# A change to a kernel

A Trainium2 kernel in Tile. Each change is traced through the code before it is run; then its result is given, and at the end why.

## The inputs

From the reference program:

~~~python
D_MODEL = 1024
BATCH = 1
SEQ = 256
DEPTH = 2
CHUNK = 64
Q_BLOCK = 128
ATT_HEADS = 8
ATT_HEAD_DIM = 64
ATT_WIDTH = ATT_HEADS * ATT_HEAD_DIM
IDX_HEADS = 8
IDX_DIM = 32
TOPK_MAX = 256
TOPK_FRACTION = 4
SSM_WIDTH = D_MODEL // 4
SSM_GROUP = 16
SSM_GROUPS = SSM_WIDTH // SSM_GROUP
SSM_STATE = 64
DT_MIN = 1e-3
DT_MAX = 1e-1
CONV_WIDTH = D_MODEL // 4
CONV_KSIZE = 31
MIX_WIDTH = ATT_WIDTH + SSM_WIDTH + CONV_WIDTH
D_FF = 2816
N_MOD = 9
NORM_EPS = 1e-6
IN_COLS = (ATT_WIDTH, ATT_HEAD_DIM, ATT_HEAD_DIM, IDX_HEADS * IDX_DIM, IDX_DIM, IDX_HEADS, SSM_WIDTH, 2 * CONV_WIDTH)
IN_WIDTH = sum(IN_COLS)
IN_SPLITS = tuple(int(s) for s in np.cumsum(IN_COLS)[:-1])
kernel_name = 'chunk_causal_hybrid_dsa_s5_conformer'
_first_inputs = setup_inputs
_narrow_inputs = setup_inputs
~~~

The reference program's inputs, by name, type and shape:

~~~text
x: float32 [1, 256, 1024]
c: float32 [1, 1024]
mod_w: float32 [2, 1024, 9216]
mod_b: float32 [2, 9216]
ffn1_norm: float32 [2, 1024]
ffn1_w_gu: float32 [2, 1024, 5632]
ffn1_w_down: float32 [2, 2816, 1024]
mix_norm: float32 [2, 1024]
w_in: float32 [2, 1024, 1704]
w_out: float32 [2, 1024, 1024]
att_out_norm: float32 [2, 512]
ssm_out_norm: float32 [2, 256]
conv_out_norm: float32 [2, 256]
ssm_a_re: float32 [2, 16, 64]
ssm_a_im: float32 [2, 16, 64]
ssm_log_dt: float32 [2, 16]
ssm_b_re: float32 [2, 16, 64, 16]
ssm_b_im: float32 [2, 16, 64, 16]
ssm_c_re: float32 [2, 16, 16, 64]
ssm_c_im: float32 [2, 16, 16, 64]
ssm_d: float32 [2, 16, 16]
ssm_w_glu: float32 [2, 256, 512]
conv_w_dw: float32 [2, 31, 256]
conv_b_dw: float32 [2, 256]
conv_ln_g: float32 [2, 256]
conv_ln_b: float32 [2, 256]
conv_w_pw: float32 [2, 256, 256]
ffn2_norm: float32 [2, 1024]
ffn2_w_gu: float32 [2, 1024, 5632]
ffn2_w_down: float32 [2, 2816, 1024]
final_norm: float32 [1024]
~~~

## The kernel

This version passes the check below. Parts that the changes do not touch are left out, as marked.

~~~python
import math
from contextlib import ExitStack
import concourse.bass as bass
import concourse.tile as tile
from concourse import mybir
from concourse._compat import with_exitstack
from concourse.masks import make_identity
F32 = mybir.dt.float32
F32R = mybir.dt.float32r
BF16 = mybir.dt.bfloat16
I32 = mybir.dt.int32
AF = mybir.ActivationFunctionType
ALU = mybir.AluOpType
PSUM = bass.MemoryType.PSUM
P = 128
D = 1024
KD = D // P
EPS = 1e-6
UN = 1024
RB = 4
HB = 5
SPILLED = (6, 7)
HOOK0 = {0: 2, 1: 1, 2: 1, 3: 1, 4: 1, 8: 1, 9: 9}
HOOK1 = {1: 1, 6: 1, 7: 9}
# ... lines 25 to 29 left out
G = 16
GC = 16
NCH = 32
TC = 8
TAPS = 31
class Stream:
    def __init__(self, nc, raw_p, hl_p):
        self.nc, self.raw_p, self.hl_p = nc, raw_p, hl_p
        self.units = []
# ... lines 39 to 44 stand in the diff
            u["raw"] = self.raw_p.tile([P, UN], F32, tag="raw", name="raw")
            u["load"](u["raw"])
            self.loaded += 1
    def prep_one(self):
        nc = self.nc
        self.load_upto(self.prepped + RB)
        u = self.units[self.prepped]
        raw = u["raw"]
        if u["kind"] == "w":
            n = u["n"]
            hi = self.hl_p.tile([P, UN], F32R, tag="hi", name="hi")
            lo = self.hl_p.tile([P, UN], F32R, tag="lo", name="lo")
# ... lines 57 to 62 stand in the diff
        self.prepped += 1
        self.load_upto(self.prepped + RB)
    def ahead(self):
        while self.prepped < len(self.units) and (
# ... lines 67 to 75 stand in the diff
    def done(self, n=1):
        self.used += n
        self.ahead()
@with_exitstack
def kernel_body(
    ctx: ExitStack,
    tc: tile.TileContext,
    x, c, mod_w, mod_b, ffn1_norm, ffn1_w_gu, ffn1_w_down, mix_norm, w_in, w_out,
    att_out_norm, ssm_out_norm, conv_out_norm, ssm_a_re, ssm_a_im, ssm_log_dt,
    ssm_b_re, ssm_b_im, ssm_c_re, ssm_c_im, ssm_d, ssm_w_glu, conv_w_dw, conv_b_dw,
    conv_ln_g, conv_ln_b, conv_w_pw, ffn2_norm, ffn2_w_gu, ffn2_w_down, final_norm,
    out,
):
    nc = tc.nc
    L = mod_w.shape[0]
    FF = ffn1_w_down.shape[1]
    NJ = FF // 256
    const = ctx.enter_context(tc.tile_pool(name="const", bufs=1))
    raw_p = ctx.enter_context(tc.tile_pool(name="raw", bufs=RB))
    hl_p = ctx.enter_context(tc.tile_pool(name="hl", bufs=HB))
    row_p = ctx.enter_context(tc.tile_pool(name="row", bufs=1))
    one_p = ctx.enter_context(tc.tile_pool(name="one", bufs=1))
    two_p = ctx.enter_context(tc.tile_pool(name="two", bufs=2))
    sm_p = ctx.enter_context(tc.tile_pool(name="sm", bufs=4))
# ... lines 100 to 109 stand in the diff
        return pool.tile([P, 512], F32, tag="b", name=nm)
    zid = const.tile([P, 240], F32, name="zid")
    nc.gpsimd.memset(zid, 0.0)
    ident = zid[:, :P]
    make_identity(nc, ident, nomemset=True)
# ... lines 115 to 118 left out
    dmask = const.tile([P, G], F32, name="dmask")
# ... lines 120 to 122 left out
    for i in range(1):
        bias_t.append(const.tile([P, 512], F32, name=f"bias{i}"))
        nc.gpsimd.memset(bias_t[i], 0.0)
    xt = []
    c_rows = s1([KD, P], F32, "c_rows")
    nc.sync.dma_start(c_rows, c.rearrange("o (k p) -> (o k) p", p=P))
    for t in range(2):
        xt.append(const.tile([P, D], F32, name=f"x{t}"))
# ... lines 131 to 137 left out
        ps = bank(ps_m, "ps_c")
# ... lines 139 to 143 left out
        for nm, v in (("b_dw", conv_b_dw), ("ln_g", conv_ln_g), ("ln_b", conv_ln_b)):
# ... lines 145 to 150 left out
        ps = bank(ps_m, "ps_ca")
# ... lines 152 to 154 left out
    def rsqrt_col(v):
# ... lines 156 to 158 left out
        nc.vector.tensor_scalar(y.bitcast(I32), v.bitcast(I32), -0.5, magic, op0=ALU.mult, op1=ALU.add)
        for _ in range(2):
# ... lines 161 to 163 left out
            nc.vector.scalar_tensor_tensor(a, y, v, y, op0=ALU.mult, op1=ALU.mult)
            nc.vector.scalar_tensor_tensor(b, a, -10.0 / 3.0 * s * s, a, op0=ALU.add, op1=ALU.mult)
            nc.vector.scalar_tensor_tensor(y2, b, 5.0 * s ** 4, y, op0=ALU.add, op1=ALU.mult)
            y = y2
            s = 8.0 / 3.0 * s ** 5
        return y
    def rms_col(parts, n, scale=1.0):
# ... lines 171 to 177 stand in the diff
            nc.vector.tensor_scalar(ms, ss[:, 0:1], ss[:, 1:2], EPS, op0=ALU.add, op1=ALU.add)
        else:
            nc.vector.tensor_scalar_add(ms, ss[:, 0:1], EPS)
        return rsqrt_col(ms)
    def split_T(ps, hi, lo):
        nc.scalar.activation(hi, ps, AF.Copy)
        nc.vector.tensor_sub(lo, ps, hi.bitcast(F32))
    xTh, xTl = {}, {}
    def new_xT(t):
        xTh[t] = one_p.tile([P, KD, P], F32R, tag=f"xTh{t}", name=f"xTh{t}")
        xTl[t] = one_p.tile([P, KD, P], F32R, tag=f"xTl{t}", name=f"xTl{t}")
    def adaln(t, a_row, b_row):
        xas = [s2([P, 512], "xa") for _ in range(2)]
        new_xT(t)
        rstd = rms_col([xt[t][:, :512], xt[t][:, 512:]], D)
        for h in range(2):
            cs = slice(512 * h, 512 * h + 512)
            nc.vector.tensor_mul(xas[h], xt[t][:, cs], a_row[:, cs])
        for h in range(2):
            cs = slice(512 * h, 512 * h + 512)
# ... lines 198 to 203 left out
    def mm3(ps, xh, xl, wh, wl, start, stop):
        nc.tensor.matmul(ps, xh, wh, start=start, stop=False)
        nc.tensor.matmul(ps, xh, wl, start=False, stop=False)
        nc.tensor.matmul(ps, xl, wh, start=False, stop=stop)
    def residual(t, ps, g_row):
        for h in range(2):
            cs = slice(512 * h, 512 * h + 512)
            y = s2([P, 512], "ytmp")
            nc.vector.tensor_mul(y, ps[h], g_row[:, cs])
            nc.vector.tensor_add(xt[t][:, cs], xt[t][:, cs], y)
    st = Stream(nc, raw_p, hl_p)
    rows = {}
    finished = []
    norms = [(ffn1_norm, 1), (mix_norm, 4), (ffn2_norm, 7)]
    def mod_units(l, m):
        res = []
        for half in range(2):
            s = {}
            c0 = m * D + 512 * half
            def use_fn(q, s=s, half=half, c0=c0):
                def use(raw):
                    if q == 0:
# ... lines 226 to 231 left out
                        if half == 0 and m not in SPILLED:
                            rows[(l, m)] = row_p.tile([P, D], F32, tag=("b", "a", "g")[m % 3], name=f"row{l}_{m}")
# ... lines 234 to 248 left out
                def load(raw):
                    nc.sync.dma_start(
                        raw.rearrange("p (k n) -> p k n", k=2),
                        mod_w[l, 256 * q:256 * q + 256, c0:c0 + 512].rearrange("(k p) n -> p k n", p=P))
# ... lines 253 to 256 left out
    def mod_flush():
        while finished:
            l, m, half, acc = finished.pop(0)
            kind = m % 3
            ps = bank(ps_m, "ps_mod")
            nc.tensor.matmul(ps, ones, acc, start=True, stop=True)
            if m in SPILLED:
                if half == 0:
                    spill[(l, m)] = tc.dram_tile([1, D], F32, name=f"spill{l}_{m}")
                r = s2([1, 512], "sprow")
                nc.scalar.activation(r, ps[0:1, :], AF.Copy)
                nc.scalar.dma_start(spill[(l, m)][:, 512 * half:512 * half + 512], r)
                continue
            r = rows[(l, m)][:, 512 * half:512 * half + 512]
            if kind == 0:
                nc.scalar.activation(r, ps, AF.Copy)
            elif kind == 1:
                nc.vector.scalar_tensor_tensor(r, ps, 1.0, r, op0=ALU.add, op1=ALU.mult)
            else:
                nc.scalar.activation(r, ps, AF.Copy, scale=1.0 if m == 5 else 0.5)
    def unspill(l):
        for m in SPILLED:
            rows[(l, m)] = row_p.tile([P, D], F32, tag=("b", "a", "g")[m % 3], name=f"row{l}_{m}")
            nc.sync.dma_start(rows[(l, m)], spill[(l, m)][0].partition_broadcast(P))
            if m % 3 == 1:
                for h in range(2):
                    nr = s2([P, 512], "nrow")
                    cs = slice(512 * h, 512 * h + 512)
                    nc.sync.dma_start(nr, norms[m // 3][0][l, cs].partition_broadcast(P))
                    nc.vector.scalar_tensor_tensor(rows[(l, m)][:, cs], rows[(l, m)][:, cs], 1.0, nr, op0=ALU.add, op1=ALU.mult)
    def gu_units(w, l, j):
        res = []
        for h in range(4):
            def load(raw, h=h):
                v = raw.rearrange("p (k n) -> p k n", k=2)
                for s in range(2):
                    nc.sync.dma_start(
                        v[:, :, 256 * s:256 * s + 256],
                        w[l, 256 * h:256 * h + 256, FF * s + 256 * j:FF * s + 256 * j + 256].rearrange(
                            "(k p) n -> p k n", p=P))
            res.append({"kind": "w", "n": UN, "load": load})
        return res
    def k_unit(w, l, k):
        def load(raw):
            nc.sync.dma_start(raw, w[l, P * k:P * k + P, :])
        return {"kind": "w", "n": UN, "load": load}
    def ffn_units(wg, wd, l):
        res = []
# ... lines 305 to 312 left out
    IN_N = {i: sum(n for _, n in IN_TILES[i]) for i in IN_TILES}
    def in_units(l):
        res = []
        for i in IN_ORDER:
            n = IN_N[i]
            per = 4 if n < 256 else 2
            for h in range(8 // per):
                def load(raw, i=i, n=n, per=per, h=h):
                    v = raw[:, :per * n].rearrange("p (k n) -> p k n", k=per)
                    o = 0
                    for c0, w_ in IN_TILES[i]:
                        nc.sync.dma_start(
                            v[:, :, o:o + w_],
                            w_in[l, P * per * h:P * per * (h + 1), c0:c0 + w_].rearrange("(k p) n -> p k n", p=P))
                        o += w_
# ... lines 328 to 339 stand in the diff
                q += 1
        return res
    def M(*lm):
        r = []
        for l, m in lm:
            if l < L:
                r += mod_units(l, m)
        return r
# ... lines 348 to 368 stand in the diff
            for t in range(2):
                s = s1([P, 256], F32, "silu")
                nc.scalar.activation(s, ps[t][:, :256], AF.Silu)
                h = s1([P, 256], F32, "h")
                nc.vector.tensor_mul(h, s, ps[t][:, 256:])
                hs.append(h)
            return hs
        def tr(j, hs):
            hT = []
            for t in range(2):
# ... lines 379 to 417 stand in the diff
        e = nc.gpsimd
        def T(nm, shape=None):
            return const.tile([P] + (shape or [NL]), F32, name="sp_" + nm)
        def B(nm, shape):
            n = math.prod(shape)
            if not pool8 or pool8[-1][1] + n > 2048:
                pool8.append([b8([P, 2048], "sp_tmp"), 0])
# ... lines 425 to 427 left out
            return v_ if len(shape) == 1 else v_.rearrange("p (d n) -> p d n", d=shape[0])
        pool8 = []
        ra = s1([NL, 2, P], F32, "sp_rows")
        for i, v in enumerate((ssm_a_re, ssm_a_im)):
# ... lines 432 to 436 left out
        ps = bank(ps_m, "ps_sp")
# ... lines 438 to 443 left out
        dar, th, mag = B("dar", [NL]), B("th", [NL]), B("mag", [NL])
# ... lines 445 to 464 left out
        nc.scalar.activation(hf, r, AF.Sin, scale=0.5)
# ... lines 466 to 526 left out
        ssm.update(cA=cA, cB=cB, oA=oA, oB=oB, er=er, ei=ei, m8=m8)
    SS = {}
    def ssm_layer(l):
        e = nc.gpsimd
        gs = slice(G * l, G * l + G)
        def T(nm, shape, dtype=F32):
            if nm in ("br", "bi", "CR", "CI", "Cm", "drow", "Dd", "Km", "et1", "et2"):
                return s2([P] + shape, nm) if nm in ("br", "bi") else s1([P] + shape, dtype, nm)
            if nm == "crr":
                return s2([P] + shape, nm)
            if nm in ("W", "wtmp"):
                return b8([P] + shape, nm)
            return one_p.tile([P] + shape, dtype, tag="sl_" + nm, name="sl_" + nm)
        br, bi = T("br", [G, GC]), T("bi", [G, GC])
        for h in range(2):
            nc.gpsimd.dma_start(br[64 * h:64 * h + 64], ssm_b_re[l].rearrange("g p j -> p g j"))
            nc.gpsimd.dma_start(bi[64 * h:64 * h + 64], ssm_b_im[l].rearrange("g p j -> p g j"))
        crr = T("crr", [2, 2, P])
        for i, v in enumerate((ssm_c_re, ssm_c_im)):
            for h in range(2):
                nc.gpsimd.dma_start(crr[:, i, :, 64 * h:64 * h + 64],
# ... lines 548 to 559 stand in the diff
        nc.gpsimd.dma_start(nrm[:, 768:1024], conv_out_norm[l].partition_broadcast(P))
        ps = bank(ps_m, "ps_cT")
        for i in range(2):
            for o in range(2):
                nc.tensor.transpose(ps[:, 256 * i + 128 * o:256 * i + 128 * o + 128], crr[:, i, o, :], ident)
        CR, CI = T("CR", [G, GC]), T("CI", [G, GC])
        nc.scalar.activation(CR.rearrange("p g i -> p (g i)"), ps[:, 0:256], AF.Copy)
        nc.scalar.activation(CI.rearrange("p g i -> p (g i)"), ps[:, 256:512], AF.Copy)
        Cm = T("Cm", [G, GC])
        e.tensor_copy(Cm[0:64], CR[0:64])
        e.tensor_scalar_mul(Cm[64:128], CI[64:128], -1.0)
        W = T("W", [G, 8, GC])
        O = T("O", [G, 8, GC])
        tmp = T("wtmp", [G, 8, GC])
        def co(a):
            return a[:, :, gs].rearrange("p (d o) g -> p g d o", o=1).to_broadcast([P, G, 8, GC])
# ... lines 576 to 581 left out
        Ec, Es = T("Ec", [G, NCH]), T("Es", [G, NCH])
# ... lines 583 to 600 left out
        D8 = T("D8", [G, NCH])
# ... lines 602 to 612 left out
        R = T("R", [G, P])
# ... lines 614 to 618 left out
        ps = bank(ps_m, "ps_K")
# ... lines 620 to 624 left out
        for ct in range(2):
            for a in range(4):
                e.tensor_copy(wrp[:, 4 * ct:4 * ct + 4, 32 * a:32 * a + 32],
                              wrow[:, 256 * a + 128 * ct:256 * a + 128 * ct + 128].rearrange("b (c q) -> b q c", q=4))
        ps = bank(ps_m, "ps_wc")
        for i in range(8):
            nc.tensor.transpose(ps[:, 8 * i:8 * i + 8], wrp[:, i, :], ident[:8, :8])
        wcol = s1([P, 64], F32, "wcol")
        nc.scalar.activation(wcol, ps[:, :64], AF.Copy)
        W4 = T("W4", [64, 32])
        e.tensor_mul(W4, mask32.rearrange("p (o c) -> p o c", o=1).to_broadcast([P, 64, 32]),
                     wcol.rearrange("p (n o) -> p n o", o=1).to_broadcast([P, 64, 32]))
        Tp = T("Tp", [8, G, GC])
        for q in range(4):
            ps = bank(ps_m, "ps_T")
            for i in range(2):
                s = 16 * (7 - (2 * q + i))
                nc.tensor.matmul(ps[:, 256 * i:256 * i + 256], zid[:, s:s + P], Km.rearrange("p g i -> p (g i)"),
# ... lines 643 to 650 stand in the diff
        kT = one_p.tile([P, 256], F32, tag="kT", name="kT")
        kiT = one_p.tile([P, 256], F32, tag="kiT", name="kiT")
        qiT = s2([P, 2, 2, P], "qiT")
        qT = [s2([P, 4, P], "qT") for _ in range(2)]
        uT = one_p.tile([P, 2, 288], F32, tag="uT", name="uT")
        UU = b8([P, UW * 8], "UU")
        Ub = UU[0:NCH, :2048].rearrange("c (a n) -> c a n", a=8)
        def merge(t, piece, k0, nk, pool):
            pt = bank(pool, "ps_mg")
            for k in range(nk):
                nc.tensor.transpose(pt[:, P * k:P * k + P], piece[:, P * k:P * k + P], ident)
            split_T(pt[:, :P * nk], xTh[t][:, k0:k0 + nk, :].rearrange("p k n -> p (k n)"),
# ... lines 663 to 684 stand in the diff
                nc.scalar.activation(qi, ps[t][:, 256:512], AF.Copy)
                pt = bank(ps_m, "ps_qiT")
                for k in range(2):
                    nc.tensor.transpose(pt[:, P * k:P * k + P], qi[:, P * k:P * k + P], ident)
                nc.scalar.activation(qiT[:, t].rearrange("p k n -> p (k n)"), pt[:, :256], AF.Copy)
        def t2_part(ps):
            for t in range(2):
                kk = s1([P, 2, 64], F32, "kk")
                kid = s1([P, 4, 32], F32, "kid")
                nc.scalar.activation(kk, ps[t][:, 0:64].rearrange("p (o n) -> p o n", o=1).to_broadcast([P, 2, 64]), AF.Copy)
                nc.vector.tensor_copy(kid, ps[t][:, 128:160].rearrange("p (o n) -> p o n", o=1).to_broadcast([P, 4, 32]))
                nc.scalar.activation(vsb[:, t, :], ps[t][:, 64:128], AF.Copy)
                nc.vector.tensor_scalar_mul(wis[:, t, :], ps[t][:, 160:168], 8 ** -0.5)
                pt = bank(ps_m, "ps_kT")
                nc.tensor.transpose(pt[:, 0:P], kk.rearrange("p o n -> p (o n)"), ident)
                nc.tensor.transpose(pt[:, P:2 * P], kid.rearrange("p o n -> p (o n)"), ident)
                nc.scalar.activation(kT[:, P * t:P * t + P], pt[:, 0:P], AF.Copy)
# ... lines 702 to 710 stand in the diff
                    nc.tensor.transpose(pt[:, P * k:P * k + P], u2[:, P * k:P * k + P], ident)
                nc.scalar.activation(uT[:, :, 30 + P * t:30 + P * t + P],
                                     pt[:, :256].rearrange("p (k n) -> p k n", k=2), AF.Copy, scale=0.5)
        def t1_part(ps):
            for t in range(2):
                q = s2([P, 512], "qsb")
                nc.scalar.activation(q, ps[t], AF.Copy)
                pt = bank(ps_m, "ps_qT")
                for k in range(4):
                    nc.tensor.transpose(pt[:, P * k:P * k + P], q[:, P * k:P * k + P], ident)
                nc.vector.tensor_copy(qT[t].rearrange("p k n -> p (k n)"), pt)
        maskb = {}
        pieces = []
        def att_index(t):
            nk = P * (t + 1)
            idx = s1([P, 256], F32, "idx")
            for b in range(4):
                ps = bank(ps_a, "ps_idx")
                for i in range(2):
                    nc.tensor.matmul(ps[:, nk * i:nk * i + nk], qiT[32 * b:32 * b + 32, t, i, :],
                                     kiT[32 * b:32 * b + 32, :nk], start=True, stop=True)
                rl = s2([P, 512], "rl")
                nc.scalar.activation(rl[:, :2 * nk], ps[:, :2 * nk], AF.Relu, scale=32 ** -0.5)
                for i in range(2):
                    h = b + 4 * i
                    if h == 0:
                        nc.vector.tensor_scalar_mul(idx[:, :nk], rl[:, :nk], wis[:, t, 0:1])
                    else:
                        nc.vector.scalar_tensor_tensor(idx[:, :nk], rl[:, nk * i:nk * i + nk], wis[:, t, h:h + 1],
                                                       idx[:, :nk], op0=ALU.mult, op1=ALU.add)
                yield
            nc.vector.memset(idx[0:64, nk - 64:nk], NEG_INADM)
            for r in range(8):
                m8 = sm_p.tile([P, 8], F32, tag="m8", name="m8")
                nc.vector.max(m8, idx[:, :nk])
                nc.vector.match_replace(idx[:, :nk], m8, idx[:, :nk], NEG_TAKEN)
                yield
            mb = s1([P, 256], BF16, "maskb")
            nc.vector.tensor_scalar(mb[:, :nk], idx[:, :nk], NEG_CUT, MASK_BIAS, op0=ALU.is_gt, op1=ALU.mult)
            maskb[t] = mb
            yield
        def att_main(t):
# ... lines 753 to 759 left out
            for b in range(nb):
# ... lines 761 to 767 left out
                hs = slice(hb[0], hb[-1] + 1, 2)
                nc.vector.tensor_reduce(mx[:, hs], ps.rearrange("p (h n) -> p h n", h=hpb), axis=mybir.AxisListType.X, op=ALU.max)
                nc.vector.tensor_scalar_mul(nmx[:, hs], mx[:, hs], -0.125)
                for i, h in enumerate(hb):
                    nc.scalar.activation(Pm[:, h, :nk], ps[:, nk * i:nk * i + nk], AF.Exp, bias=nmx[:, h:h + 1],
                                         scale=0.125, accum_out=sums[:, h:h + 1])
# ... lines 774 to 777 left out
            for b in range(nb):
                pt = bank(ps_a, "ps_PT")
# ... lines 780 to 788 left out
                yield
            o = s2([P, 512], "osb")
            nc.vector.tensor_mul(o.rearrange("p (h n) -> p h n", h=8), po.rearrange("p (h n) -> p h n", h=8),
                                 rin.rearrange("p (h o) -> p h o", o=1).to_broadcast([P, 8, 64]))
            yield
            rs = rms_col([o], 512)
            nc.vector.scalar_tensor_tensor(o, o, rs, nrm[:, 0:512], op0=ALU.mult, op1=ALU.mult)
            merge(t, o, 0, 4, ps_m)
            yield
        def ssm_thread():
            R, O, Tp, Ec, Es, D8 = (SS[n] for n in ("R", "O", "Tp", "Ec", "Es", "D8"))
            Ug = UU[32:32 + NCH, :2048].rearrange("c (g a j) -> c g a j", g=G, a=8)
            Ub4 = Ub.rearrange("c a (g j) -> c g a j", g=G)
            nc.vector.tensor_copy(Ug[:, 0:8], Ub4[:, 0:8])
            nc.scalar.activation(Ug[:, 8:16], Ub4[:, 8:16], AF.Copy)
# ... lines 804 to 833 stand in the diff
            z3 = z2.rearrange("p (g n) -> p g n", g=G)
            nc.vector.tensor_mul(z3[:, :, 0:NCH - 1], Vs3[:, :, 0:NCH - 1], Es[:, :, 0:NCH - 1])
            nc.vector.tensor_sub(X[:, :, 1:NCH], X[:, :, 1:NCH], z3[:, :, 0:NCH - 1])
            yield
            py = bank(ps_a, "ps_Y")
            for g4 in range(4):
                for gq in range(4):
                    g = 4 * gq + g4
                    o_ = py[32 * gq:32 * gq + 32, P * g4:P * g4 + P]
                    nc.tensor.matmul(o_, U[:, g, :], Tp[:, :, g, :], start=True, stop=False, tile_position=(0, 32 * gq))
                for gq in range(4):
                    g = 4 * gq + g4
# ... lines 846 to 862 stand in the diff
                        yt[:, t, 64 * gq:64 * gq + 64],
                        ye[32 * gq + 16 * t:32 * gq + 16 * t + 16].rearrange("c a g i -> c a (g i)"))
            yield
            for t in range(2):
# ... lines 867 to 880 stand in the diff
                nc.vector.scalar_tensor_tensor(s, s, rs, nrm[:, 512:768], op0=ALU.mult, op1=ALU.mult)
                pieces.append((t, s, 4, 2))
                yield
        def conv_thread():
# ... lines 885 to 890 stand in the diff
                    for q in range(4):
                        nc.tensor.matmul(pc[32 * q:32 * q + 32, 256 * ct:256 * ct + 256], SS["W4"][:, 32 * ct + 8 * q + b, :],
# ... lines 893 to 899 stand in the diff
            yield
            cg, cl = offs["ln_g"] + 2 * l, offs["ln_b"] + 2 * l
            for t in range(2):
                pt = bank(ps_m, "ps_cy")
                for ct in range(2):
                    nc.tensor.transpose(pt[:, P * ct:P * ct + P], ya[:, ct, P * t:P * t + P], ident)
                bs = sm_p.tile([P, 6], F32, tag="bs", name="bs")
                mv = sm_p.tile([P, 2], F32, tag="mv", name="mv")
                nc.vector.bn_stats(bs, pt[:, :256])
                nc.vector.bn_aggr(mv, bs)
# ... lines 910 to 975 stand in the diff
        st.prep_one()
    mod_flush()
    for t in range(2):
        adaln(t, rows[(0, 1)], rows[(0, 0)])
    def chain(*gens):
        for g_ in gens:
            yield from g_
    def stages(gen, at):
        def hook(j):
            if j in at:
                for _ in range(at[j]):
                    next(gen, None)
        return hook
# ... lines 989 to 1018 stand in the diff
        'conv_ln_g', 'conv_ln_b', 'conv_w_pw', 'ffn2_norm', 'ffn2_w_gu', 'ffn2_w_down', 'final_norm']
_OUTS = [((1, 256, 1024), 'float32')]
def kernel(**inputs):
    import numpy as _np
# ... lines 1023 to 1028 left out
    for name in _INS:
        a = _np.ascontiguousarray(inputs[name])
        arrays[f"in_{name}_dram"] = a
        args.append(nc.dram_tensor(f"in_{name}_dram", a.shape, _mybir.dt.from_np(a.dtype), kind="ExternalInput").ap())
    for i, (shape, dtype) in enumerate(_OUTS):
        dt = _mybir.dt.from_np(_np.dtype(dtype))
        args.append(nc.dram_tensor(f"out_{i}_dram", shape, dt, kind="ExternalOutput").ap())
# ... lines 1036 to 1038 left out
    got = tuple(r.results[0][f"out_{i}_dram"] for i in range(len(_OUTS)))
    return got[0]
~~~

## The check

Each version is built for the chip and then run in the instruction-level simulator with its race detector on. The run must end, and the outputs must be finite and agree with the reference within bounds. A version can fail by a data race, a semaphore race, a deadlock, NaN or inf, wrong values, a read of memory that it has not written, or a refusal by the build. The simulator fills memory that was never written with NaN and refuses most reads of bytes that still belong to an earlier tile. Tile gives a tile its slot at its first write; tiles of one tag take their slots in the order in which the code first writes them, while other ready work may be reordered; a deadlock over slots is found when the kernel is built.

## Change 1, to the kernel above

~~~diff
--- before.py
+++ after.py
@@ -39,6 +39,7 @@
         self.loaded = self.prepped = self.got = 0
         self.used = self.wprep = 0
         self.ready = []
+        self.names = []
     def load_upto(self, n):
         while self.loaded < min(n, len(self.units)):
             u = self.units[self.loaded]
@@ -57,6 +58,7 @@
             nc.scalar.activation(hi[:, :n], raw[:, :n], AF.Copy)
             nc.vector.tensor_sub(lo[:, :n], raw[:, :n], hi[:, :n].bitcast(F32))
             self.ready.append((hi, lo))
+            self.names.append(u.get("name"))
             self.wprep += 1
         else:
             u["use"](raw)
@@ -67,9 +69,10 @@
             self.units[self.prepped]["kind"] != "w" or self.wprep < self.used + HB - 1
         ):
             self.prep_one()
-    def get(self):
+    def get(self, name=None):
         while len(self.ready) <= self.got:
             self.prep_one()
+        assert self.names[self.got] == name, (self.names[self.got], name)
         r = self.ready[self.got]
         self.got += 1
         return r
@@ -100,10 +103,12 @@
     ps_g = ctx.enter_context(tc.tile_pool(name="ps_g", bufs=2, space=PSUM))
     ps_a = ctx.enter_context(tc.tile_pool(name="ps_a", bufs=4, space=PSUM))
     ps_m = ctx.enter_context(tc.tile_pool(name="ps_m", bufs=2, space=PSUM))
-    def s1(shape, dtype, nm):
-        return two_p.tile(shape, dtype, tag="s1", name=nm, bufs=13)
-    def s2(shape, nm):
-        return two_p.tile(shape, F32, tag="s2", name=nm, bufs=9)
+    S1B = {"a": 4, "s": 4, "c": 5}
+    S2B = {"a": 6, "s": 6}
+    def s1(shape, dtype, nm, tg="a"):
+        return two_p.tile(shape, dtype, tag="s1" + tg, name=nm, bufs=S1B[tg])
+    def s2(shape, nm, tg="a"):
+        return two_p.tile(shape, F32, tag="s2" + tg, name=nm, bufs=S2B[tg])
     def b8(shape, nm):
         return two_p.tile(shape, F32, tag="b8", name=nm, bufs=2)
     def bank(pool, nm):
@@ -171,7 +176,7 @@
         ss = sm_p.tile([P, 2], F32, tag="ss", name="ss")
         for i, a in enumerate(parts):
             w = a.shape[-1]
-            j = s1([P, 512], BF16, "junk")
+            j = s1([P, 512], BF16, "junk", "c")
             nc.scalar.activation(j[:, :w], a, AF.Square, scale=scale * n ** -0.5, accum_out=ss[:, i:i + 1])
         ms = sm_p.tile([P, 1], F32, tag="ms", name="ms")
         if len(parts) == 2:
@@ -328,12 +333,20 @@
                 res.append({"kind": "w", "n": per * n, "load": load, "tile": i, "per": per, "h": h})
         return res
     OUT_ORDER = [4, 5, 6, 7, 0, 1, 2, 3]
+    def glu_unit(l):
+        def load(raw):
+            nc.sync.dma_start(raw.rearrange("p (k n) -> p k n", k=2), ssm_w_glu[l].rearrange("(k p) n -> p k n", p=P))
+        return {"kind": "w", "n": 1024, "load": load, "name": "glu"}
+    def pw_unit(l):
+        def load(raw):
+            for q in range(4):
+                nc.sync.dma_start(raw[32 * q:32 * q + 32, :512].rearrange("c (k n) -> c k n", k=2),
+                                  conv_w_pw[l].rearrange("(k c q) n -> q c k n", k=2, q=4)[q])
+        return {"kind": "w", "n": 512, "load": load, "name": "pw"}
     def mix(units, mods):
-        if not mods:
-            return units
-        res, q = [], 0
+        res, q, n0 = [], 0, HB + 1
         for i, u in enumerate(units):
-            want = (i + 1) * len(mods) // len(units)
+            want = min(len(mods), max(0, i + 1 - n0) * len(mods) // (len(units) - n0 - 4))
             res.append(u)
             while q < want:
                 res.append(mods[q])
@@ -348,21 +361,36 @@
     st.units += M((0, 0), (0, 1))
     for l in range(L):
         st.units += mix(ffn_units(ffn1_w_gu, ffn1_w_down, l), M((l, 2), (l, 3), (l, 4), (l, 6), (l, 7)))
-        st.units += mix(in_units(l) + [k_unit(w_out, l, k) for k in OUT_ORDER], M((l, 5)))
+        st.units += mix(in_units(l) + [glu_unit(l), pw_unit(l)] + [k_unit(w_out, l, k) for k in OUT_ORDER], M((l, 5)))
         st.units += mix(ffn_units(ffn2_w_gu, ffn2_w_down, l), M((l, 8), (l + 1, 0), (l + 1, 1)))
-    def ffn(l, m0, hook=None):
+    def sweep(n, part, skew, after=None):
+        if skew:
+            us = [st.get() for _ in range(n)]
+            for t in range(2):
+                for i in range(n):
+                    part(t, i, us[i])
+                    if t == 1:
+                        st.done()
+                if after:
+                    mod_flush()
+                    after(t)
+        else:
+            for i in range(n):
+                u = st.get()
+                for t in range(2):
+                    part(t, i, u)
+                st.done()
+    def ffn(l, m0, finish, hook=None):
         yps = {}
         hTs = {}
         def gu(j):
             ps = [bank(ps_g, f"ps_gu{t}") for t in range(2)]
-            for h in range(4):
-                hi, lo = st.get()
-                for t in range(2):
-                    for k4 in range(2):
-                        k = 2 * h + k4
-                        cs = slice(512 * k4, 512 * k4 + 512)
-                        mm3(ps[t], xTh[t][:, k, :], xTl[t][:, k, :], hi[:, cs], lo[:, cs], k == 0, k == 7)
-                st.done()
+            def part(t, h, u):
+                for k4 in range(2):
+                    k = 2 * h + k4
+                    cs = slice(512 * k4, 512 * k4 + 512)
+                    mm3(ps[t], xTh[t][:, k, :], xTl[t][:, k, :], u[0][:, cs], u[1][:, cs], k == 0, k == 7)
+            sweep(4, part, j == 0)
             return ps
         def act(ps):
             hs = []
@@ -379,39 +407,36 @@
                 ps = bank(ps_m, "ps_hT")
                 for k in range(2):
                     nc.tensor.transpose(ps[:, P * k:P * k + P], hs[t][:, P * k:P * k + P], ident)
-                hi = s1([P, 2, P], F32R, "hTh")
-                lo = s1([P, 2, P], F32R, "hTl")
+                hi = s1([P, 2, P], F32R, "hTh", "s")
+                lo = s1([P, 2, P], F32R, "hTl", "c")
                 split_T(ps[:, :256], hi.rearrange("p k n -> p (k n)"), lo.rearrange("p k n -> p (k n)"))
                 hT.append((hi, lo))
             hTs[j] = hT
-        def down(j):
-            if j == 0:
+        def down(j0, n):
+            if j0 == 0:
                 for t in range(2):
                     yps[t] = [bank(ps_a, f"ps_y{t}{h}") for h in range(2)]
-            hT = hTs.pop(j)
-            for k in range(2):
-                wh, wl = st.get()
-                for t in range(2):
-                    hi, lo = hT[t]
-                    for h in range(2):
-                        cs = slice(512 * h, 512 * h + 512)
-                        mm3(yps[t][h], hi[:, k, :], lo[:, k, :], wh[:, cs], wl[:, cs],
-                            j == 0 and k == 0, j == NJ - 1 and k == 1)
-                st.done()
-        hs = None
-        for j in range(NJ + 1):
-            if j < NJ:
-                ps = gu(j)
-                hs_new = act(ps)
-            if j > 0:
-                down(j - 1)
-            if j < NJ:
-                tr(j, hs_new)
-            mod_flush()
+            def part(t, i, u):
+                j, k = j0 + i // 2, i % 2
+                hi, lo = hTs[j][t]
+                for h in range(2):
+                    cs = slice(512 * h, 512 * h + 512)
+                    mm3(yps[t][h], hi[:, k, :], lo[:, k, :], u[0][:, cs], u[1][:, cs],
+                        j == 0 and k == 0, j == NJ - 1 and k == 1)
+            last = j0 + n == NJ
+            sweep(2 * n, part, last, (lambda t: finish(t, yps[t])) if last else None)
+        for j in range(NJ):
+            ps = gu(j)
+            hs = act(ps)
+            if 0 < j < NJ - 1:
+                down(j - 1, 1)
+            tr(j, hs)
+            if j < NJ - 1:
+                mod_flush()
             if hook:
                 hook(j * 11 // NJ)
-        for t in range(2):
-            residual(t, yps[t], rows[(l, m0 + 2)])
+        down(NJ - 2, 2)
+        mod_flush()
     NL = L * G
     ssm = {}
     def ssm_small():
@@ -548,12 +573,6 @@
                                     v[l].rearrange("(o g) i p -> (g i) o p", o=2))
         drow = T("drow", [G, GC])
         nc.gpsimd.dma_start(drow.rearrange("p g i -> p (g i)"), ssm_d[l].rearrange("g i -> (g i)").partition_broadcast(P))
-        wglu = T("wglu", [2, 512])
-        nc.gpsimd.dma_start(wglu, ssm_w_glu[l].rearrange("(k p) n -> p k n", p=P))
-        wpw = T("wpw", [2, 256])
-        for q in range(4):
-            nc.gpsimd.dma_start(wpw[32 * q:32 * q + 32],
-                                conv_w_pw[l].rearrange("(k c q) n -> q c k n", k=2, q=4)[q])
         nrm = T("nrm", [D])
         nc.gpsimd.dma_start(nrm[:, 0:512], att_out_norm[l].partition_broadcast(P))
         nc.gpsimd.dma_start(nrm[:, 512:768], ssm_out_norm[l].partition_broadcast(P))
@@ -643,8 +662,8 @@
                                  start=True, stop=True)
             nc.scalar.activation(Tp[:, 2 * q:2 * q + 2].rearrange("p a g i -> p (a g i)"), ps, AF.Copy)
         yield
-        SS.update(W4=W4, R=R, O=O, Tp=Tp, Ec=Ec, Es=Es, D8=D8, wglu=wglu, wpw=wpw, nrm=nrm)
-    def mixer(l):
+        SS.update(W4=W4, R=R, O=O, Tp=Tp, Ec=Ec, Es=Es, D8=D8, nrm=nrm)
+    def mixer(l, finish):
         nrm = SS["nrm"]
         vsb = one_p.tile([P, 2, 64], F32, tag="vsb", name="vsb")
         wis = one_p.tile([P, 2, 8], F32, tag="wis", name="wis")
@@ -663,22 +682,22 @@
                     xTl[t][:, k0:k0 + nk, :].rearrange("p k n -> p (k n)"))
         nc.gpsimd.memset(uT[:, :, 0:30], 0.0)
         nc.gpsimd.memset(uT[:, :, 286:288], 0.0)
-        def in_tile(i):
+        def in_tile(i, skew=False, between=None):
             n = IN_N[i]
             per = 4 if n < 256 else 2
             ps = [bank(ps_g, f"ps_in{t}") for t in range(2)]
-            for h in range(8 // per):
-                hi, lo = st.get()
-                for t in range(2):
-                    for kk in range(per):
-                        k = per * h + kk
-                        cs = slice(n * kk, n * kk + n)
-                        mm3(ps[t][:, :n], xTh[t][:, k, :], xTl[t][:, k, :], hi[:, cs], lo[:, cs], k == 0, k == 7)
-                st.done()
+            def part(t, h, u):
+                for kk in range(per):
+                    k = per * h + kk
+                    cs = slice(n * kk, n * kk + n)
+                    mm3(ps[t][:, :n], xTh[t][:, k, :], xTl[t][:, k, :], u[0][:, cs], u[1][:, cs], k == 0, k == 7)
+                if between and t == 1:
+                    between(h)
+            sweep(8 // per, part, skew)
             return ps
         def t0_part(ps):
             for t in range(2):
-                u = s1([P, 256], F32, "usb")
+                u = s1([P, 256], F32, "usb", "s")
                 nc.scalar.activation(u, ps[t][:, 0:256], AF.Copy)
                 nc.scalar.dma_start(Ub[16 * t:16 * t + 16], u)
                 qi = s1([P, 256], F32, "qisb")
@@ -702,9 +721,9 @@
                 nc.vector.tensor_copy(kiT[:, P * t:P * t + P], pt[:, P:2 * P])
         def t3_part(ps):
             for t in range(2):
-                th = s1([P, 256], F32, "cth")
+                th = s1([P, 256], F32, "cth", "c")
                 nc.scalar.activation(th, ps[t][:, 256:512], AF.Tanh, scale=0.5)
-                u2 = s1([P, 256], F32, "cu2")
+                u2 = s1([P, 256], F32, "cu2", "c")
                 nc.vector.scalar_tensor_tensor(u2, th, 1.0, ps[t][:, 0:256], op0=ALU.add, op1=ALU.mult)
                 pt = bank(ps_m, "ps_uT")
                 for k in range(2):
@@ -804,30 +823,30 @@
             ps = bank(ps_a, "ps_U")
             for g in range(G):
                 nc.tensor.transpose(ps[:, NCH * g:NCH * g + NCH], Ug[:, g].rearrange("c a j -> c (a j)"), ident[32:32 + NCH, 32:32 + NCH])
-            U = s2([P, G, NCH], "U")
+            U = s2([P, G, NCH], "U", "s")
             nc.scalar.activation(U.rearrange("p g n -> p (g n)"), ps, AF.Copy)
             yield
             psv = bank(ps_a, "ps_V")
             for g in range(G):
                 nc.tensor.matmul(psv[:, NCH * g:NCH * g + NCH], R[:, g, :], U[:, g, :], start=True, stop=True)
-            Vs = s2([P, 512], "Vs")
+            Vs = s2([P, 512], "Vs", "s")
             nc.scalar.activation(Vs[0:64, :], psv[64:128, :], AF.Copy)
             nc.scalar.activation(Vs[64:128, :], psv[0:64, :], AF.Copy)
             yield
-            z = s2([P, 512], "z")
-            z2 = s2([P, 512], "z2")
+            z = s2([P, 512], "z", "s")
+            z2 = s2([P, 512], "z2", "s")
             ec, es = Ec.rearrange("p g n -> p (g n)"), Es.rearrange("p g n -> p (g n)")
             nc.vector.tensor_mul(z, psv, ec)
             nc.vector.tensor_mul(z2, Vs, es)
             nc.vector.tensor_add(z, z, z2)
             yield
-            Z = s2([P, G, NCH], "Z")
+            Z = s2([P, G, NCH], "Z", "s")
             Zf = Z.rearrange("p g n -> p (g n)")
             nc.vector.tensor_tensor_scan(Zf, D8.rearrange("p g n -> p (g n)"), z, 0.0, op0=ALU.mult, op1=ALU.add)
             nc.scalar.activation(Vs[0:64, :], Zf[64:128, :], AF.Copy)
             nc.scalar.activation(Vs[64:128, :], Zf[0:64, :], AF.Copy)
             yield
-            X = s2([P, G, NCH], "X")
+            X = s2([P, G, NCH], "X", "s")
             nc.gpsimd.memset(X[:, :, 0:1], 0.0)
             Vs3 = Vs.rearrange("p (g n) -> p g n", g=G)
             nc.vector.tensor_mul(X[:, :, 1:NCH], Z[:, :, 0:NCH - 1], Ec[:, :, 0:NCH - 1])
@@ -846,17 +865,18 @@
                     o_ = py[32 * gq:32 * gq + 32, P * g4:P * g4 + P]
                     nc.tensor.matmul(o_, X[:, g, :], O[:, g].rearrange("p a i -> p (a i)"), start=False, stop=True, tile_position=(0, 32 * gq))
             yield
-            yg = s2([P, 512], "yg")
+            yg, yh = s2([P, 512], "yg", "s"), s2([P, 512], "yh", "s")
             nc.scalar.activation(yg, py, AF.Square)
+            nc.scalar.activation(yh, py, AF.Copy, scale=0.5)
             nc.vector.tensor_scalar(yg, yg, 0.044715, 1.0, op0=ALU.mult, op1=ALU.add)
             nc.vector.tensor_mul(yg, yg, py)
             nc.scalar.activation(yg, yg, AF.Tanh, scale=math.sqrt(2.0 / math.pi))
-            ye = s2([P, 8, 4, GC], "ye")
+            ye = s2([P, 8, 4, GC], "ye", "s")
             for g4 in range(4):
                 nc.vector.scalar_tensor_tensor(
                     ye[:, :, g4, :], yg[:, P * g4:P * g4 + P].rearrange("p (a i) -> p a i", a=8), 1.0,
-                    py[:, P * g4:P * g4 + P].rearrange("p (a i) -> p a i", a=8), op0=ALU.add, op1=ALU.mult)
-            yt = s2([P, 2, 256], "yt")
+                    yh[:, P * g4:P * g4 + P].rearrange("p (a i) -> p a i", a=8), op0=ALU.add, op1=ALU.mult)
+            yt = s2([P, 2, 256], "yt", "s")
             for gq in range(4):
                 for t in range(2):
                     nc.scalar.dma_start(
@@ -867,14 +887,19 @@
                 pt = bank(ps_m, "ps_yT")
                 for k in range(2):
                     nc.tensor.transpose(pt[:, P * k:P * k + P], yt[:, t, P * k:P * k + P], ident)
-                yT = s1([P, 2, P], F32, "yT")
-                nc.scalar.activation(yT.rearrange("p k n -> p (k n)"), pt[:, :256], AF.Copy, scale=0.5)
+                yTh, yTl = s1([P, 2, P], F32R, "yTh", "s"), s1([P, 2, P], F32R, "yTl", "s")
+                split_T(pt[:, :256], yTh.rearrange("p k n -> p (k n)"), yTl.rearrange("p k n -> p (k n)"))
+                if t == 0:
+                    wg = st.get("glu")
                 pg = bank(ps_a, "ps_glu")
                 for k in range(2):
-                    nc.tensor.matmul(pg, yT[:, k, :], SS["wglu"][:, k, :], start=(k == 0), stop=(k == 1))
-                th = s1([P, 256], F32, "sth")
+                    cs = slice(512 * k, 512 * k + 512)
+                    mm3(pg, yTh[:, k, :], yTl[:, k, :], wg[0][:, cs], wg[1][:, cs], k == 0, k == 1)
+                if t == 1:
+                    st.done()
+                th = s1([P, 256], F32, "sth", "s")
                 nc.scalar.activation(th, pg[:, 256:512], AF.Tanh, scale=0.5)
-                s = s1([P, 256], F32, "ss_")
+                s = s1([P, 256], F32, "ss_", "s")
                 nc.vector.scalar_tensor_tensor(s, th, 1.0, pg[:, 0:256], op0=ALU.add, op1=ALU.mult)
                 rs = rms_col([s], 256, 0.5)
                 nc.vector.tensor_scalar_mul(s, s, 0.5)
@@ -885,6 +910,7 @@
             U4 = b8([P, 4, 2, UW], "U4")
             for a in range(4):
                 nc.scalar.dma_start(U4[32 * a:32 * a + 32], uT[:, :, a:a + UW])
+            yield
             pc = bank(ps_a, "ps_cv")
             for ct in range(2):
                 for b in range(8):
@@ -893,7 +919,7 @@
                                          U4[:, q, ct, 4 * b:4 * b + 256], start=(b == 0), stop=(b == 7),
                                          tile_position=(0, 32 * q))
             yield
-            ya = s2([P, 2, 256], "ya")
+            ya = s2([P, 2, 256], "ya", "s")
             cb = offs["b_dw"] + 2 * l
             for ct in range(2):
                 nc.scalar.activation(ya[:, ct, :], pc[:, 256 * ct:256 * ct + 256], AF.Identity, bias=col_a[:, cb + ct:cb + ct + 1])
@@ -910,66 +936,87 @@
                 v = sm_p.tile([P, 1], F32, tag="ms", name="cv")
                 nc.vector.tensor_scalar_add(v, mv[:, 1:2], EPS)
                 rs = rsqrt_col(v)
-                yn = s1([P, 256], F32, "yn")
+                yn = s1([P, 256], F32, "yn", "c")
                 nc.vector.tensor_scalar(yn, pt[:, :256], mv[:, 0:1], rs, op0=ALU.subtract, op1=ALU.mult)
                 yield
                 pt = bank(ps_m, "ps_cyT")
                 for ct in range(2):
                     nc.tensor.transpose(pt[:, P * ct:P * ct + P], yn[:, P * ct:P * ct + P], ident)
-                zz = s1([P, 2, P], F32, "czz")
-                tz = s1([P, 2, P], F32, "ctz")
+                zz, tz = s1([P, 2, P], F32, "czz", "c"), s1([P, 2, P], F32, "ctz", "c")
                 for ct in range(2):
                     a_, b_ = col_a[:, cg + ct:cg + ct + 1], col_a[:, cl + ct:cl + ct + 1]
                     nc.scalar.activation(tz[:, ct, :], pt[:, P * ct:P * ct + P], AF.Tanh, bias=b_, scale=a_)
                     nc.scalar.activation(zz[:, ct, :], pt[:, P * ct:P * ct + P], AF.Identity, bias=b_, scale=a_)
                 nc.vector.scalar_tensor_tensor(zz, tz, 1.0, zz, op0=ALU.add, op1=ALU.mult)
+                zh, zl = s1([P, 2, P], F32R, "zh", "c"), s1([P, 2, P], F32R, "zl", "c")
+                split_T(zz, zh, zl)
+                if t == 0:
+                    wp = st.get("pw")
                 pw = bank(ps_a, "ps_pw")
                 for ct in range(2):
-                    nc.tensor.matmul(pw[:, :256], zz[:, ct, :], SS["wpw"][:, ct, :], start=(ct == 0), stop=(ct == 1))
+                    cs = slice(256 * ct, 256 * ct + 256)
+                    mm3(pw[:, :256], zh[:, ct, :], zl[:, ct, :], wp[0][:, cs], wp[1][:, cs], ct == 0, ct == 1)
+                if t == 1:
+                    st.done()
                 rs = rms_col([pw[:, :256]], 256)
-                cm = s1([P, 256], F32, "cm")
+                cm = s1([P, 256], F32, "cm", "c")
                 nc.vector.scalar_tensor_tensor(cm, pw[:, :256], rs, nrm[:, 768:1024], op0=ALU.mult, op1=ALU.mult)
                 pieces.append((t, cm, 6, 2))
                 yield
-        def run(*gens):
-            gens = list(gens)
-            while gens:
-                for g_ in list(gens):
-                    try:
-                        next(g_)
-                    except StopIteration:
-                        gens.remove(g_)
-        ps = in_tile(0)
+        def adv(g_, n=1):
+            for _ in range(n):
+                next(g_, None)
+        def fin(*gens):
+            for g_ in gens:
+                for _ in g_:
+                    pass
+        ps = in_tile(0, True)
         t0_part(ps)
         ps = in_tile(2)
         t2_part(ps)
-        run(att_index(0))
-        run(att_index(1))
-        run(ssm_thread())
-        ps = in_tile(3)
+        i0, i1, sg = att_index(0), att_index(1), ssm_thread()
+        adv(i0, 4)
+        adv(i1, 4)
+        adv(sg, 2)
+        nbt = [0]
+        def bt(h):
+            adv(i0, 2)
+            adv(i1, 2)
+            if nbt[0] < 5:
+                adv(sg)
+            nbt[0] += 1
+        ps = in_tile(3, between=bt)
         t3_part(ps)
-        run(conv_thread())
-        ps = in_tile(1)
+        cg_ = conv_thread()
+        adv(cg_)
+        ps = in_tile(1, between=bt)
         t1_part(ps)
+        fin(i0, i1)
+        adv(cg_)
         for t in range(2):
             new_xT(t)
+        a0, a1 = att_main(0), att_main(1)
+        adv(cg_)
+        adv(a0, 2)
+        adv(sg)
+        adv(a1, 2)
+        fin(sg)
+        adv(a1, 2)
+        adv(a0, 2)
+        fin(cg_)
         for p_ in pieces:
             merge(*p_, ps_m)
-        run(att_main(0))
-        run(att_main(1))
+        fin(a0, a1)
         mod_flush()
         unspill(l)
         yps = {t: [bank(ps_a, f"ps_y{t}{h}") for h in range(2)] for t in range(2)}
-        for n_, k in enumerate(OUT_ORDER):
-            wh, wl = st.get()
-            for t in range(2):
-                for h in range(2):
-                    cs = slice(512 * h, 512 * h + 512)
-                    mm3(yps[t][h], xTh[t][:, k, :], xTl[t][:, k, :], wh[:, cs], wl[:, cs], n_ == 0, n_ == KD - 1)
-            st.done()
-            mod_flush()
-        for t in range(2):
-            residual(t, yps[t], rows[(l, 5)])
+        def part(t, n_, u):
+            for h in range(2):
+                cs = slice(512 * h, 512 * h + 512)
+                k = OUT_ORDER[n_]
+                mm3(yps[t][h], xTh[t][:, k, :], xTl[t][:, k, :], u[0][:, cs], u[1][:, cs], n_ == 0, n_ == KD - 1)
+        sweep(4, part, False)
+        sweep(4, lambda t, i, u: part(t, 4 + i, u), True, lambda t: finish(t, yps[t]))
     setup_cols()
     st.load_upto(RB)
     while st.units[st.prepped]["kind"] != "w":
@@ -989,30 +1036,36 @@
     def setup_gen():
         setup_cols2()
         yield
+    def final(t):
+        if t == 0:
+            rows["f"] = row_p.tile([P, D], F32, tag="a", name="fnrow")
+            nc.gpsimd.dma_start(rows["f"], final_norm.partition_broadcast(P))
+        rstd = rms_col([xt[t][:, :512], xt[t][:, 512:]], D)
+        for h in range(2):
+            cs = slice(512 * h, 512 * h + 512)
+            yo = s2([P, 512], "yo")
+            nc.vector.scalar_tensor_tensor(yo, xt[t][:, cs], rstd, rows["f"][:, cs], op0=ALU.mult, op1=ALU.mult)
+            nc.sync.dma_start(out[0, t * P:(t + 1) * P, cs], yo)
     for l in range(L):
         if l == 0:
             h1 = stages(chain(setup_gen(), ssm_small(), ssm_layer(0)), HOOK0)
         else:
             h1 = None
-        ffn(l, 0, h1)
-        for t in range(2):
+        def after_ffn1(t, ps, l=l):
+            residual(t, ps, rows[(l, 2)])
             adaln(t, rows[(l, 4)], rows[(l, 3)])
-        mixer(l)
-        for t in range(2):
+        def after_mix(t, ps, l=l):
+            residual(t, ps, rows[(l, 5)])
             adaln(t, rows[(l, 7)], rows[(l, 6)])
-        ffn(l, 6, stages(ssm_layer(l + 1), HOOK1) if l + 1 < L else None)
-        if l + 1 < L:
-            for t in range(2):
+        def after_ffn2(t, ps, l=l):
+            residual(t, ps, rows[(l, 8)])
+            if l + 1 < L:
                 adaln(t, rows[(l + 1, 1)], rows[(l + 1, 0)])
-    fn = row_p.tile([P, D], F32, tag="a", name="fnrow")
-    nc.gpsimd.dma_start(fn, final_norm.partition_broadcast(P))
-    for t in range(2):
-        rstd = rms_col([xt[t][:, :512], xt[t][:, 512:]], D)
-        for h in range(2):
-            cs = slice(512 * h, 512 * h + 512)
-            yo = s2([P, 512], "yo")
-            nc.vector.scalar_tensor_tensor(yo, xt[t][:, cs], rstd, fn[:, cs], op0=ALU.mult, op1=ALU.mult)
-            nc.sync.dma_start(out[0, t * P:(t + 1) * P, cs], yo)
+            else:
+                final(t)
+        ffn(l, 0, after_ffn1, h1)
+        mixer(l, after_mix)
+        ffn(l, 6, after_ffn2, stages(ssm_layer(l + 1), HOOK1) if l + 1 < L else None)
 _INS = ['x', 'c', 'mod_w', 'mod_b', 'ffn1_norm', 'ffn1_w_gu', 'ffn1_w_down', 'mix_norm', 'w_in', 'w_out',
         'att_out_norm', 'ssm_out_norm', 'conv_out_norm', 'ssm_a_re', 'ssm_a_im', 'ssm_log_dt',
         'ssm_b_re', 'ssm_b_im', 'ssm_c_re', 'ssm_c_im', 'ssm_d', 'ssm_w_glu', 'conv_w_dw', 'conv_b_dw',
~~~

### Trace

1. Hunks in order.
- `Stream`: `names` beside `ready`, and an assert in `get`.
- `s1` (13 slots) becomes tags s1a 4, s1s 4, s1c 5; `s2` (9) becomes s2a 6, s2s 6. `junk` goes to "c".
- `glu_unit`, `pw_unit` put two weights on the stream; `mix` delays the mods by 6 weights and ends them 4 early.
- `sweep`; `ffn` takes `finish`, with skewed first gu and last down (pairs j=9,10).
- `ssm_layer`: `wglu`, `wpw` removed.
- Mixer: `between` hook, tag changes, `yh`, split `yTh/yTl` and `zh/zl`, new interleaving of five generators, skewed last half of w_out.
- Main loop: `final`, `after_*` callbacks.

2. Space. s2 grows 3 slots x 2048 B = 6144 B per partition. Removed: `wglu` 2*512*4 = 4096 B and `wpw` 2*256*4 = 2048 B. s1 keeps 13 slots, with a largest visible tile of 1024 B. The visible change is 0 bytes.

3. Does the assert hold? Ordinary units have no "name", so None meets None. The list order is in_units, glu, pw, w_out. `ssm_thread` segments: U(1), V(2), z(3), Z(4), X(5), py(6), yt(7), t=0 with `st.get("glu")`(8), t=1(9). `adv(sg, 2)` runs 1-2. `bt` advances `sg` at most 5 times (`nbt[0] < 5`): 3-7. So segment 8 cannot fall inside `in_tile(1)`; it runs at the later `adv(sg)`. `conv_thread`: U4, pc, ya, t0 yn, t0 with `get("pw")`. Three single `adv(cg_)` calls stop after ya; `pw` comes in `fin(cg_)`, after `fin(sg)`. The order is glu, pw, w_out, as listed.

4. FFN order. Calls give gu0; gu1, down0; ... gu9, down8; gu10, then down9, down10. The old loop gave gu10, down9, down10 at its end: the same stream order. The unit list itself is left out, but the old consumption matched it.

5. Can a skewed sweep exhaust hi/lo? It holds 4 units without `done`; there are 5 slots, and `ahead` stops at `used + HB - 1`, that is used+4. The fourth get needs wprep = used+4. A fifth slot remains, so no prep waits on a later reader. Glu is held from segment 8 to 9 with no other get between.

6. Mods and rows. For ffn: 66 weights, n0 = 6, denominator 56. All mods are placed by i+1 = 62. After j=9, used = 40+18 = 58, so wprep reaches 62 and the mods after that weight are prepped too; the flush at j=9 takes them. Skipping the flush at j=10 therefore leaves nothing pending. The first mod follows weight index 6 or later, prepped when used >= 3 of the new phase. Both `finish` calls of the previous phase are already issued, so the one-slot row tags "g", "b", "a" have their old readers behind them. Mixer: 4+2+4+4 in_units (from the widths 512, 168, 512, 512) + 2 + 8 = 24, denominator 14, all mods by weight 20; used = 16 after pw, so `mod_flush()` before `unspill` sees them.

7. Does `finish(0)` damage t=1? `adaln` makes a new `xTh[0]`, while t=1 reads `xTh[1]` or `hTs[j][1]`. The t=0 matmuls that read the old tile precede it. `yps[0]` is complete: its stop flag falls at the last part of t=0. Closed.

8. s1 slots. At the ffn tail hTh for j=9,10 and both t take 4 of s1s (4), hTl 4 of s1c (5); `junk` in `finish(0)` takes the fifth or a freed one. ssm: ss_0 with yTh1, yTl1 is 3, later ss_0, sth, ss_1 is 3. conv: cm0, zz, zh, zl is 4, and cm0, zz, tz, zh, zl is 5 at most. s1a in the mixer: idx0, idx1, then the two maskb, is 4.

9. s1a during the ffn hook. `ssm_layer` writes drow, CR, CI, Cm before the left-out lines that start at 576: 4. `act` then wants silu, h for two t. If drow and Cm live across a yield, is h1 stuck behind drow, Cm, h0, silu1? The transposes of h0 (`tr`, t=0) need only h0 and a ps_m bank; they are ready work that may go ahead of h1's first write, and they free h0. Two persistent tiles then fit. Three would not. The yields in lines 576 to 624 are left out, so the count across a yield cannot be formed; this remains an open risk, not a finding.

10. s2 slots. s2s at Z: U, Vs, z, z2, Z = 5 (U lives until the py matmuls); at X, z is dead: U, Vs, z2, Z, X = 5 of 6. Then yg, yh, ye, yt is 4, and ya joins yt. s2a in the mixer: qiT, two qT, and a transient such as rl or qsb, plus osb later when qiT is dead. The accumulator's allocator is left out; with two of them this still reaches about 6.

11. PSUM and b8. ps_a has 4 banks: psv or py plus one transient ps_idx during `bt`; later pg, pw and attention banks follow each other in code. The w_out yps come after `fin(a0, a1)`. b8: UU ends at segment 1's transposes, U4 at the pc matmuls; both are finished in code before att_main starts.

12. Values and operands. The 0.5 moves from the yT copy to `yh = 0.5*py`, and `(tanh+1)*yh` is the same product. `split_T` gives F32R hi and lo; `mm3` pairs F32R with F32R. `tensor_sub` in `split_T(pt...)` has one PSUM input, within the Trainium skill's limit on the PSUM page of one PSUM tensor input for VectorE. `split_T(zz, zh, zl)` has two SBUF inputs, both starting at partition 0, so the VectorE page's quadrant hang does not arise. The four pw DMAs fill all 128 rows of columns 0:512, exactly the `n=512` that prep reads; glu fills 1024.

13. First writes. `new_xT` for the mixer comes after `in_tile(1)` and before any merge; pieces fill k=4..7, attention k=0..3. att_index needs 13 advances: 4 given, up to 16 in `bt`, the rest by `fin(i0, i1)` before att_main reads `maskb`. `rows["f"]` is made at t=0 and tag "a" was last read in after_mix.

14. Forecast. No fault follows from the printed lines. The riskiest new access is the out-of-turn `st.get("glu")`, closed by `if nbt[0] < 5:` and by `fin(sg)` before `fin(cg_)`. The remaining doubt is a slot deadlock in s1a or s2a through omitted allocations. A pass is expected.

Verdict before the run: it passes the check (chance of passing: 71 in 100).

### Result

The version passed the check.

## Why change 1 passed

A near version read memory that it had not written, or went out of bounds:

~~~text
RuntimeError: Attempt to read data for sbuf tensor row0_5_2397 (id: 477) accessed memory that's potentially conflicting with
  - row0_2_311 (line 235, id: 80)
~~~

From that version to this one (the hunks that bear on the fault; 7 others are left out):

~~~diff
--- before.py
+++ after.py
@@ -340,11 +343,9 @@
                 nc.sync.dma_start(raw[32 * q:32 * q + 32, :512].rearrange("c (k n) -> c k n", k=2),
                                   conv_w_pw[l].rearrange("(k c q) n -> q c k n", k=2, q=4)[q])
-        return {"kind": "w", "n": 512, "load": load}
+        return {"kind": "w", "n": 512, "load": load, "name": "pw"}
     def mix(units, mods):
-        if not mods:
-            return units
-        res, q = [], 0
+        res, q, n0 = [], 0, HB + 1
         for i, u in enumerate(units):
-            want = (i + 1) * len(mods) // len(units)
+            want = min(len(mods), max(0, i + 1 - n0) * len(mods) // (len(units) - n0 - 4))
             res.append(u)
             while q < want:
@@ -372,4 +373,5 @@
                         st.done()
                 if after:
+                    mod_flush()
                     after(t)
         else:
~~~

The gate row `row0_5` is the one that broke. `rows[(l, 5)]` takes the single "g" slot after `row0_2`, and `mod_flush` writes it one 512-column half at a time. In the near version `want = (i + 1) * len(mods) // len(units)` ran over 24 weights and 8 mods. At the flush before `unspill(l)`, used is 16, so prep reached weight 20 and only 20*8//24 = 6 mods: half 0 was finished (4), half 1 was not (2 of 4). The remaining mods were prepped by used = 20, but the skewed sweep called `after(t)` with no flush. `residual` would then read columns 512 to 1023 of `row0_5` before their first write, in bytes of `row0_2`. The message names that pair; that `residual` is the reader is likely, being the only printed reader of the row.

Two changes each keep this right. The new `want` reaches 8 mods at weight 20 ((20-6)*8//14 = 8), so the earlier flush writes both halves. And `mod_flush()` now stands directly before `after(t)`. Either one alone, not run. The rule, that a tile must be written before it is read, comes from the check and the message. The pass settles nothing about the chip, where the near version would likely use stale gate values.

The trace in hindsight. The forecast was right. Step 6 decided it: "all mods by weight 20; used = 16 after pw, so `mod_flush()` before `unspill` sees them" is the count that the near version misses, with 6 of 8 mods at weight 20. It did not name the new flush inside `sweep`, a second protection. These details of the trace are wrong, without effect on the verdict. Step 1 counts five interleaved generators, but there are six: `i0`, `i1`, `sg`, `cg_`, `a0` and `a1`. Step 11 puts a transient `ps_idx` beside `bt`, but `adv(i0, 4)` and `adv(i1, 4)` already issue all of those banks before `bt` is first called. Step 14 ranked the glu fetch as riskiest, while the near run stopped at the gate row. The pass settles the open slot doubts of steps 9, 10 and 14 for this build: no deadlock in s1a or s2a, although the yields in lines 576 to 624 and the allocator of attention accumulators are left out. Step 4 rested on the left-out unit list.

To carry over. When prepared work is interleaved with weights and a consumer callback moves earlier, count how many producer units are prepped and flushed, half by half, at the last flush before the callback's first read.
